# Start-up of layer 0: load order, the shift modulation computed in plain fp32 on TensorE, and its spreading over the first two projection loops

A Trainium2 kernel in Tile, reviewed for correctness before it was run.

## The reference

~~~python
import math
import jax
import jax.numpy as jnp
from jax import lax
import numpy as np
D_MODEL = 1024
BATCH = 1
SEQ = 128
DEPTH = 2
DEC_BATCH = 1
DEC_SEQ = 512
PAST_LEN = 128
GRID_W = 64
ROPE_BASE = 10000.0
EPS = 1e-6
Q_BLOCK = 128
CHUNK = 128
D_FF = 4 * D_MODEL
N_MOD = 6
H_A = 4
NOPE_A = 64
ROPE_A = 32
V_A = 64
Q_RANK = 256
KV_RANK = 128
H_B = 4
DH_B = 32
H_C = 8
P_C = 64
N_C = 64
G_C = 2
CONV_K = 5
D_INNER = H_C * P_C
CONV_DIM = D_INNER + 2 * G_C * N_C
SPLIT_SIZES = (Q_RANK, KV_RANK, ROPE_A, H_B * 2 * DH_B, H_B * 2 * DH_B, H_B * 2 * DH_B, D_INNER, CONV_DIM, 2 * H_C)
D_IN_PROJ = sum(SPLIT_SIZES)
MIX_WIDTH = H_A * V_A + H_B * 2 * DH_B + D_INNER
kernel_name = 'hybrid_mla_diff_ssd_flow_step'
def rmsnorm(x, g):
    xf = x.astype(jnp.float32)
    y = xf * lax.rsqrt(jnp.mean(xf * xf, axis=-1, keepdims=True) + EPS)
    return (y * g.astype(jnp.float32)).astype(x.dtype)
def grid_angles(n_tok, rot_dim):
    n_rows = n_tok // GRID_W
    rows = jnp.repeat(jnp.arange(n_rows, dtype=jnp.float32), GRID_W)
    cols = jnp.tile(jnp.arange(GRID_W, dtype=jnp.float32), n_rows)
    half = rot_dim // 2
    freqs = ROPE_BASE ** (-jnp.arange(0, half, 2, dtype=jnp.float32) / half)
    return rows[:, None] * freqs, cols[:, None] * freqs
def axial_rope(x, ang_r, ang_c):
    half = x.shape[-1] // 2
    extra = (1,) * (x.ndim - 3)
    def rot(xa, ang):
        m = xa.shape[-1] // 2
        cos = jnp.cos(ang).reshape(ang.shape[0], *extra, m)
        sin = jnp.sin(ang).reshape(ang.shape[0], *extra, m)
        x1 = xa[..., :m].astype(jnp.float32)
        x2 = xa[..., m:].astype(jnp.float32)
        return jnp.concatenate([x1 * cos - x2 * sin, x2 * cos + x1 * sin], axis=-1)
    out = jnp.concatenate([rot(x[..., :half], ang_r), rot(x[..., half:], ang_c)], axis=-1)
    return out.astype(x.dtype)
def to_query_blocks(q):
    b, n = q.shape[:2]
    return jnp.moveaxis(q.reshape(b, n // Q_BLOCK, Q_BLOCK, *q.shape[2:]), 1, 0)
def from_query_blocks(o):
    nb, b = o.shape[:2]
    return jnp.moveaxis(o, 0, 1).reshape(b, nb * Q_BLOCK, *o.shape[3:])
def softmax_attention(q, k, v):
    scale = q.shape[-1] ** -0.5
    kf = k.astype(jnp.float32)
    vf = v.astype(jnp.float32)
    def one_block(qb):
        s = jnp.einsum('bqhd,bkhd->bhqk', qb.astype(jnp.float32), kf) * scale
        p = jax.nn.softmax(s, axis=-1)
        return jnp.einsum('bhqk,bkhd->bqhd', p, vf)
    return from_query_blocks(lax.map(one_block, to_query_blocks(q))).astype(v.dtype)
def differential_attention(q, k, v, lam):
    scale = q.shape[-1] ** -0.5
    kf = k.astype(jnp.float32)
    vf = v.astype(jnp.float32)
    def one_block(qb):
        s = jnp.einsum('bqhmd,bkhmd->bmhqk', qb.astype(jnp.float32), kf) * scale
        p = jax.nn.softmax(s, axis=-1)
        w = p[:, 0] - lam * p[:, 1]
        return jnp.einsum('bhqk,bkhd->bqhd', w, vf)
    return from_query_blocks(lax.map(one_block, to_query_blocks(q))).astype(v.dtype)
def diff_lambda(p, layer):
    lam_init = 0.8 - 0.6 * math.exp(-0.3 * layer)
    lq1 = p['diff_lq1'].astype(jnp.float32)
    lk1 = p['diff_lk1'].astype(jnp.float32)
    lq2 = p['diff_lq2'].astype(jnp.float32)
    lk2 = p['diff_lk2'].astype(jnp.float32)
    lam = jnp.exp(jnp.sum(lq1 * lk1)) - jnp.exp(jnp.sum(lq2 * lk2)) + lam_init
    return lam, lam_init
def ssd_scan(x, dt, a_neg, b_in, c_in, h0):
    bsz, n = x.shape[:2]
    nc = n // CHUNK
    rep = H_C // G_C
    xc = x.astype(jnp.float32).reshape(bsz, nc, CHUNK, H_C, P_C)
    bc = jnp.repeat(b_in.astype(jnp.float32), rep, axis=2).reshape(bsz, nc, CHUNK, H_C, N_C)
    cc = jnp.repeat(c_in.astype(jnp.float32), rep, axis=2).reshape(bsz, nc, CHUNK, H_C, N_C)
    dtc = dt.reshape(bsz, nc, CHUNK, H_C)
    a_cum = jnp.cumsum(dtc * a_neg, axis=2)
    seg = a_cum[:, :, :, None, :] - a_cum[:, :, None, :, :]
    lower = jnp.tril(jnp.ones((CHUNK, CHUNK), dtype=bool))[:, :, None]
    decay_in = jnp.exp(jnp.where(lower, seg, -jnp.inf))
    scores = jnp.einsum('bcihn,bcjhn->bcijh', cc, bc) * decay_in
    y_diag = jnp.einsum('bcijh,bcjh,bcjhp->bcihp', scores, dtc, xc)
    decay_end = jnp.exp(a_cum[:, :, -1:, :] - a_cum)
    states = jnp.einsum('bcjhn,bcjh,bcjhp->bchpn', bc, decay_end * dtc, xc)
    chunk_decay = jnp.exp(a_cum[:, :, -1, :])
    def step(h, inp):
        dec, st = inp
        return dec[:, :, None, None] * h + st, h
    h_final, h_prev = lax.scan(step, h0.astype(jnp.float32),
                               (jnp.moveaxis(chunk_decay, 1, 0), jnp.moveaxis(states, 1, 0)))
    h_prev = jnp.moveaxis(h_prev, 0, 1)
    y_off = jnp.einsum('bcihn,bchpn->bcihp', cc, h_prev) * jnp.exp(a_cum)[..., None]
    return (y_diag + y_off).reshape(bsz, n, H_C, P_C), h_final
def dwconv(u, w, bias):
    out = lax.conv_general_dilated(u, w[:, None, :].astype(u.dtype), window_strides=(1,),
                                   padding=[(CONV_K // 2, CONV_K // 2)],
                                   dimension_numbers=('NWC', 'WIO', 'NWC'),
                                   feature_group_count=u.shape[-1])
    return out + bias
def ssm_mixer(z, xbc, dt_raw, p, h0):
    bsz, n = z.shape[:2]
    xbc = jax.nn.silu(dwconv(xbc, p['ssm_conv_w'], p['ssm_conv_b']))
    xs, b_in, c_in = jnp.split(xbc, [D_INNER, D_INNER + G_C * N_C], axis=-1)
    xs = xs.reshape(bsz, n, H_C, P_C)
    b_in = b_in.reshape(bsz, n, G_C, N_C)
    c_in = c_in.reshape(bsz, n, G_C, N_C)
    dt = jax.nn.softplus(dt_raw.astype(jnp.float32).reshape(bsz, n, 2, H_C)
                         + p['ssm_dt_bias'].astype(jnp.float32))
    a_neg = -jnp.exp(p['ssm_A_log'].astype(jnp.float32))
    y_f, h_f = ssd_scan(xs, dt[:, :, 0], a_neg[0], b_in, c_in, h0[:, 0])
    y_b, h_b = ssd_scan(xs[:, ::-1], dt[:, ::-1, 1], a_neg[1], b_in[:, ::-1], c_in[:, ::-1], h0[:, 1])
    y = y_f + y_b[:, ::-1] + p['ssm_D'].astype(jnp.float32)[:, None] * xs.astype(jnp.float32)
    y = y.reshape(bsz, n, D_INNER) * jax.nn.silu(z.astype(jnp.float32))
    y = rmsnorm(y, p['ssm_norm_g']).astype(z.dtype)
    return y, jnp.stack([h_f, h_b], axis=1)
def mla_expand(ckv, krope, p):
    bsz, n = ckv.shape[:2]
    kv = (ckv @ p['w_ukv']).reshape(bsz, n, H_A, NOPE_A + V_A)
    k_nope, v = kv[..., :NOPE_A], kv[..., NOPE_A:]
    k_rope = jnp.broadcast_to(krope[:, :, None, :], (bsz, n, H_A, ROPE_A))
    k = rmsnorm(jnp.concatenate([k_nope, k_rope], axis=-1), p['mla_qk_norm_k'])
    return k, v
def rope_tail(x, ang_r, ang_c):
    return jnp.concatenate([x[..., :NOPE_A], axial_rope(x[..., NOPE_A:], ang_r, ang_c)], axis=-1)
def mixing_sublayer(h, p, layer, ctx):
    bsz, n, _ = h.shape
    offs = np.cumsum(SPLIT_SIZES)[:-1].tolist()
    cq, ckv, krope, dq, dk, dv, z, xbc, dt_raw = jnp.split(h @ p['w_in'], offs, axis=-1)
    q_a = (rmsnorm(cq, p['mla_q_norm_g']) @ p['w_uq']).reshape(bsz, n, H_A, NOPE_A + ROPE_A)
    q_a = rmsnorm(q_a, p['mla_qk_norm_q'])
    ckv = rmsnorm(ckv, p['mla_kv_norm_g'])
    k_a, v_a = mla_expand(ckv, krope, p)
    q_d = rmsnorm(dq.reshape(bsz, n, H_B, 2, DH_B), p['diff_q_norm_g'])
    k_d = rmsnorm(dk.reshape(bsz, n, H_B, 2, DH_B), p['diff_k_norm_g'])
    v_d = dv.reshape(bsz, n, H_B, 2 * DH_B)
    if ctx is None:
        ctx_out = (ckv, krope, k_d.reshape(bsz, n, H_B, 2 * DH_B), v_d)
        h0 = jnp.zeros((bsz, 2, H_C, P_C, N_C), jnp.float32)
    else:
        ckv_c, krope_c, kd_c, vd_c, h0 = ctx
        ang_r, ang_c = grid_angles(n, ROPE_A)
        q_a = rope_tail(q_a, ang_r, ang_c)
        k_a = rope_tail(k_a, ang_r, ang_c)
        q_d = axial_rope(q_d, ang_r, ang_c)
        k_d = axial_rope(k_d, ang_r, ang_c)
        k_ac, v_ac = mla_expand(ckv_c, krope_c, p)
        k_a = jnp.concatenate([k_ac, k_a], axis=1)
        v_a = jnp.concatenate([v_ac, v_a], axis=1)
        k_d = jnp.concatenate([kd_c.reshape(bsz, -1, H_B, 2, DH_B), k_d], axis=1)
        v_d = jnp.concatenate([vd_c, v_d], axis=1)
        ctx_out = None
    o_a = softmax_attention(q_a, k_a, v_a).reshape(bsz, n, H_A * V_A)
    lam, lam_init = diff_lambda(p, layer)
    o_d = differential_attention(q_d, k_d, v_d, lam)
    o_d = (rmsnorm(o_d, p['diff_subln_g']) * (1.0 - lam_init)).reshape(bsz, n, H_B * 2 * DH_B)
    o_c, h_last = ssm_mixer(z, xbc, dt_raw, p, h0)
    out = jnp.concatenate([o_a, o_d, o_c], axis=-1) @ p['w_out']
    if ctx is None:
        return out, (ctx_out[0], ctx_out[1], ctx_out[2], ctx_out[3], h_last)
    return out, None
def trunk_layer(x, mod, p, layer, ctx):
    shift1, scale1, gate1, shift2, scale2, gate2 = jnp.split(mod, N_MOD, axis=-1)
    h = rmsnorm(x, p['norm1_g']) * (1.0 + scale1) + shift1
    mix, ctx_out = mixing_sublayer(h, p, layer, ctx)
    x = x + gate1 * mix
    h = rmsnorm(x, p['norm2_g']) * (1.0 + scale2) + shift2
    u = jnp.square(jax.nn.relu(h @ p['w_ff1']))
    x = x + gate2 * (u @ p['w_ff2'])
    return x, ctx_out
def setup_inputs(seed: int = 0) -> dict:
    key = jax.random.key(seed)
    ks = iter(jax.random.split(key, 40))
    def nrm(shape, scale):
        return jax.random.normal(next(ks), shape, jnp.float32) * scale
    def gain(shape):
        return 1.0 + 0.02 * jax.random.normal(next(ks), shape, jnp.float32)
    dt0 = jnp.exp(jax.random.uniform(next(ks), (DEPTH, 2, H_C), jnp.float32,
                                     minval=math.log(1e-3), maxval=math.log(1e-1)))
    return {
        'x_prompt': nrm((BATCH, SEQ, D_MODEL), 1.0),
        'x_sample': nrm((DEC_BATCH, DEC_SEQ, D_MODEL), 1.0),
        'cache_mla_ckv': nrm((DEC_BATCH, DEPTH, PAST_LEN, KV_RANK), 1.0),
        'cache_mla_krope': nrm((DEC_BATCH, DEPTH, PAST_LEN, ROPE_A), 1.0),
        'cache_diff_k': nrm((DEC_BATCH, DEPTH, PAST_LEN, H_B, 2 * DH_B), 1.0),
        'cache_diff_v': nrm((DEC_BATCH, DEPTH, PAST_LEN, H_B, 2 * DH_B), 1.0),
        'state_ssm': nrm((DEC_BATCH, DEPTH, 2, H_C, P_C, N_C), 0.1),
        'c': nrm((DEC_BATCH, D_MODEL), 1.0),
        'c_ctx': nrm((D_MODEL,), 1.0),
        'norm1_g': gain((DEPTH, D_MODEL)),
        'norm2_g': gain((DEPTH, D_MODEL)),
        'w_ada': nrm((DEPTH, D_MODEL, N_MOD * D_MODEL), D_MODEL ** -0.5),
        'b_ada': nrm((DEPTH, N_MOD * D_MODEL), 0.01),
        'w_in': nrm((DEPTH, D_MODEL, D_IN_PROJ), D_MODEL ** -0.5),
        'w_out': nrm((DEPTH, MIX_WIDTH, D_MODEL), MIX_WIDTH ** -0.5),
        'mla_q_norm_g': gain((DEPTH, Q_RANK)),
        'mla_kv_norm_g': gain((DEPTH, KV_RANK)),
        'w_uq': nrm((DEPTH, Q_RANK, H_A * (NOPE_A + ROPE_A)), Q_RANK ** -0.5),
        'w_ukv': nrm((DEPTH, KV_RANK, H_A * (NOPE_A + V_A)), KV_RANK ** -0.5),
        'mla_qk_norm_q': gain((DEPTH, NOPE_A + ROPE_A)),
        'mla_qk_norm_k': gain((DEPTH, NOPE_A + ROPE_A)),
        'diff_q_norm_g': gain((DEPTH, DH_B)),
        'diff_k_norm_g': gain((DEPTH, DH_B)),
        'diff_lq1': nrm((DEPTH, DH_B), 0.1),
        'diff_lk1': nrm((DEPTH, DH_B), 0.1),
        'diff_lq2': nrm((DEPTH, DH_B), 0.1),
        'diff_lk2': nrm((DEPTH, DH_B), 0.1),
        'diff_subln_g': gain((DEPTH, 2 * DH_B)),
        'ssm_conv_w': nrm((DEPTH, CONV_K, CONV_DIM), CONV_K ** -0.5),
        'ssm_conv_b': nrm((DEPTH, CONV_DIM), 0.01),
        'ssm_A_log': jnp.log(jax.random.uniform(next(ks), (DEPTH, 2, H_C), jnp.float32, minval=1.0, maxval=16.0)),
        'ssm_dt_bias': dt0 + jnp.log(-jnp.expm1(-dt0)),
        'ssm_D': gain((DEPTH, H_C)),
        'ssm_norm_g': gain((DEPTH, D_INNER)),
        'w_ff1': nrm((DEPTH, D_MODEL, D_FF), D_MODEL ** -0.5),
        'w_ff2': nrm((DEPTH, D_FF, D_MODEL), D_FF ** -0.5),
    }
def reference(x_prompt, x_sample, cache_mla_ckv, cache_mla_krope, cache_diff_k, cache_diff_v, state_ssm,
              c, c_ctx, norm1_g, norm2_g, w_ada, b_ada, w_in, w_out, mla_q_norm_g, mla_kv_norm_g,
              w_uq, w_ukv, mla_qk_norm_q, mla_qk_norm_k, diff_q_norm_g, diff_k_norm_g,
              diff_lq1, diff_lk1, diff_lq2, diff_lk2, diff_subln_g, ssm_conv_w, ssm_conv_b,
              ssm_A_log, ssm_dt_bias, ssm_D, ssm_norm_g, w_ff1, w_ff2):
    xp = x_prompt
    xs = x_sample
    ckv_l, krope_l, kd_l, vd_l, st_l = [], [], [], [], []
    for l in range(DEPTH):
        p = dict(norm1_g=norm1_g[l], norm2_g=norm2_g[l], w_in=w_in[l], w_out=w_out[l],
                 mla_q_norm_g=mla_q_norm_g[l], mla_kv_norm_g=mla_kv_norm_g[l], w_uq=w_uq[l], w_ukv=w_ukv[l],
                 mla_qk_norm_q=mla_qk_norm_q[l], mla_qk_norm_k=mla_qk_norm_k[l],
                 diff_q_norm_g=diff_q_norm_g[l], diff_k_norm_g=diff_k_norm_g[l],
                 diff_lq1=diff_lq1[l], diff_lk1=diff_lk1[l], diff_lq2=diff_lq2[l], diff_lk2=diff_lk2[l],
                 diff_subln_g=diff_subln_g[l], ssm_conv_w=ssm_conv_w[l], ssm_conv_b=ssm_conv_b[l],
                 ssm_A_log=ssm_A_log[l], ssm_dt_bias=ssm_dt_bias[l], ssm_D=ssm_D[l], ssm_norm_g=ssm_norm_g[l],
                 w_ff1=w_ff1[l], w_ff2=w_ff2[l])
        mod_ctx = (jax.nn.silu(c_ctx) @ w_ada[l] + b_ada[l])[None, None, :]
        xp, (ckv, krope, kd, vd, st) = trunk_layer(xp, mod_ctx, p, l, None)
        ckv_l.append(ckv)
        krope_l.append(krope)
        kd_l.append(kd)
        vd_l.append(vd)
        st_l.append(st)
        mod_lat = (jax.nn.silu(c) @ w_ada[l] + b_ada[l])[:, None, :]
        xs, _ = trunk_layer(xs, mod_lat, p, l,
                            (cache_mla_ckv[:, l], cache_mla_krope[:, l], cache_diff_k[:, l],
                             cache_diff_v[:, l], state_ssm[:, l]))
    new_mla_ckv = jnp.stack(ckv_l, axis=1)
    new_mla_krope = jnp.stack(krope_l, axis=1)
    new_diff_k = jnp.stack(kd_l, axis=1)
    new_diff_v = jnp.stack(vd_l, axis=1)
    new_ssm_state = jnp.stack(st_l, axis=1)
    return (xp, xs, new_mla_ckv, new_mla_krope, new_diff_k, new_diff_v, new_ssm_state)
_drawn_inputs = setup_inputs
def setup_inputs(seed=0):
    import zlib
    import numpy as np
    out = dict(_drawn_inputs(seed))
    spreads = {}
    factors = {'cache_mla_ckv': 4.675,
     'cache_mla_krope': 8.0,
     'cache_diff_k': 2.774,
     'norm2_g': 2.991,
     'mla_q_norm_g': 8.0,
     'mla_kv_norm_g': 2.99,
     'mla_qk_norm_q': 8.0,
     'mla_qk_norm_k': 8.0,
     'diff_q_norm_g': 8.0,
     'diff_k_norm_g': 2.976,
     'diff_lq1': 8.0,
     'diff_lk1': 8.0,
     'diff_lq2': 4.534,
     'diff_lk2': 5.282,
     'diff_subln_g': 8.0,
     'ssm_conv_b': 3.831,
     'ssm_D': 8.0,
     'ssm_norm_g': 6.142}
    for name, (base, spread) in spreads.items():
        noise = np.random.default_rng([zlib.crc32(name.encode()), seed]).standard_normal(out[name].shape)
        drawn = base * np.exp(spread * noise) if base else spread * noise
        out[name] = jnp.asarray(drawn.astype(out[name].dtype))
    for name, factor in factors.items():
        out[name] = (out[name] * factor).astype(out[name].dtype)
    return out
~~~

## The kernel before

This version passed the check below.

Parts that the change does not touch are left out, as marked.

~~~python
import contextlib
import math
from contextlib import ExitStack
import numpy as np
import concourse.bass as bass
import concourse.bacc as bacc
import concourse.tile as tile
from concourse import mybir
from concourse.bass_utils import run_bass_kernel_spmd
F32 = mybir.dt.float32
F32R = mybir.dt.float32r
AF = mybir.ActivationFunctionType
ALU = mybir.AluOpType
AX = mybir.AxisListType
PSUM = bass.MemoryType.PSUM
MARK = None
P = 128
D = 1024
KD = D // P
NCTX = 128
NLAT = 512
T = NCTX + NLAT
NT = T // P
HT = T // 2
DEPTH = 2
EPS = 1e-6
D_FF = 4096
GRID_W = 64
H_A, NOPE, ROPE, V_A = 4, 64, 32, 64
QK_A = NOPE + ROPE
H_B, DH = 4, 32
H_C, P_C, N_C, G_C, CONV_K = 8, 64, 64, 2, 5
D_INNER = H_C * P_C
C_CQ, C_CKV, C_KR, C_DQ, C_DK, C_DV, C_Z, C_XBC, C_DT = 0, 256, 384, 416, 672, 928, 1184, 1696, 2464
VEC = {}
ROW = {}
# ... lines 37 to 42 left out
NVEC = _table(VEC, [("g1", 8), ("g2", 8), ("bada", 48), ("gq", 2), ("gkv", 1), ("convw", 30), ("convb", 6), ("gsub", 1), ("gssm", 4)])
NROW = _table(ROW, [("qkq", 96), ("qkk", 96), ("dqg", 32), ("dkg", 32), ("lq1", 32), ("lk1", 32), ("lq2", 32),
                    ("lk2", 32), ("alog", 16), ("dtb", 16), ("dd", 8)])
UNIT = {}
# ... lines 47 to 74 left out
NW = _table(UNIT, _units())
SLOT = 576
GW = T + 2
ADA_T = [(0, 4), (0, 5)] + [(1, j) for j in (1, 0, 2, 3, 4, 5)]
NG, NX, NXS = 48, 6, 13
NWR, NWH, NWL = 7, 6, 5
def build(nc, tc, a, ctx):
    vec, act, pool, pe = nc.vector, nc.scalar, nc.gpsimd, nc.tensor
    cp = ctx.enter_context(tc.tile_pool(name="cp", bufs=1))
    sp = ctx.enter_context(tc.tile_pool(name="sp", bufs=1))
    wp = ctx.enter_context(tc.tile_pool(name="wp", bufs=3))
    psp = ctx.enter_context(tc.tile_pool(name="psp", bufs=1, space=PSUM))
    dp = ctx.enter_context(tc.tile_pool(name="dp", bufs=1, space=bass.MemoryType.DRAM))
# ... lines 88 to 90 left out
    @contextlib.contextmanager
    def after(ins):
        with ExitStack() as st_:
            for i_ in ins:
# ... lines 95 to 107 left out
    def G(shape, dt=F32, name="g"):
        assert size(shape) <= GW, shape
        return sp.tile(list(shape), dt, tag="G", name=nm(name), bufs=NG)
    def X(shape, dt=F32, name="t"):
        assert size(shape) <= 648, shape
        return sp.tile(list(shape), dt, tag="X", name=nm(name), bufs=NX)
    def Y(shape, dt=F32, name="t"):
        assert size(shape) <= 512, shape
        return sp.tile(list(shape), dt, tag="Y", name=nm(name), bufs=NXS)
    def S(shape, tag, bufs=2, dt=F32):
        return sp.tile(list(shape), dt, tag=tag, name=nm(tag), bufs=bufs)
    def PA(name="pa"):
        return psp.tile([P, 2, 512], F32, tag="pa", name=nm(name), bufs=2)
    def PB(name="pb"):
        return psp.tile([P, 512], F32, tag="pb", name=nm(name), bufs=3)
    def PF(name="pf"):
        return psp.tile([P, 512], F32, tag="pf", name=nm(name), bufs=1)
    def f(ap):
        return ap.bitcast(F32)
    class Part:
        def __init__(self, gen, n, front=0):
            self.gen, self.n, self.k, self.live, self.front = gen, n, 0, True, front
        def step(self):
            try:
                with ahead(self.front):
# ... lines 133 to 161 left out
    masksr = cp.tile([P, 5, P], F32R, name="masksr")
    identr = cp.tile([P, P], F32R, name="identr")
    ident, ones = f(identr), f(masksr[:, 4])
    never = cp.tile([P, 2, P], F32R, name="never")
    blk2 = cp.tile([P, 2], F32, name="blk2")
    kinds = cp.tile([P, 13], F32, name="kinds")
    vecs = cp.tile([P, DEPTH, NVEC], F32, name="vecs")
    sc = cp.tile([P, KD, 2], F32, name="sc")
    sct = cp.tile([P, KD, 2], F32, name="sct")
# ... lines 171 to 173 left out
    xsave = dp.tile([P, KD, T], F32, name="xsave")
    def load_x(src, k, q=nc.sync):
        x[k] = G([P, T], name="x")
        q.dma_start(x[k], src[:, k])
    pool.memset(ones, 1.0)
    mhalf = cp.tile([P, 32], F32, name="mhalf")
    pool.memset(mhalf, -0.5)
    M_LF, M_LB, M_SF, M_SB = range(4)
    def V(l, name, i=0, n=1):
        o = VEC[name][0] + i
        return vecs[:, l, o:o + n]
    act.activation(out=sct, in_=sc, func=AF.Tanh, scale=0.5)
    vec.scalar_tensor_tensor(out=sct, in0=sct, scalar=1.0, in1=sc, op0=ALU.add, op1=ALU.mult)
    vec.tensor_scalar_mul(sc, sct, 0.5)
    def rsqrt(v, n):
        r = S([P, n], f"r{n}", 4)
        pool.tensor_tensor(out=r, in0=v, in1=mhalf[:, :n], op=ALU.pow)
        return r
    def raw_weights(l, name, h):
        off, n = UNIT[name]
        n //= 2
        raw = wp.tile([P, SLOT], F32, tag="wr", name=nm("wr"), bufs=NWR)
        nc.sync.dma_start(raw[:, :n], a["W"][l, :, off + h * n:off + (h + 1) * n])
        return raw
    class Sliced:
        def __init__(self, W, i, w, part, off=0):
            self.W, self.i, self.w, self.part, self.off = W, i, w, part, off
        def __getitem__(self, key):
            c0 = self.off + (key[1].start or 0)
            if key[1].stop is None:
                return Sliced(self.W, self.i, self.w, self.part, c0)
            h, c = divmod(c0, self.w)
            return self.W.half(self.i + h)[self.part][:, c:c + key[1].stop - (key[1].start or 0)]
    class Weights:
        def __init__(self, l, names, ahead, raws={}):
            self.l, self.names, self.ahead, self.raws, self.made = l, names, ahead, raws, []
        def half(self, i):
            end = min(i + 1 + self.ahead, 2 * len(self.names))
            while len(self.made) < end:
                n, h = self.names[len(self.made) // 2], len(self.made) % 2
                w = UNIT[n][1] // 2
                raw = self.raws[n][h] if h < len(self.raws.get(n, ())) else raw_weights(self.l, n, h)
                hi = wp.tile([P, SLOT], F32R, tag="wh", name=nm("wh"), bufs=NWH)
                lo = wp.tile([P, SLOT], F32R, tag="wl", name=nm("wl"), bufs=NWL)
                act.copy(out=hi[:, :w], in_=raw[:, :w])
                (pool if n in ON_POOL else vec).tensor_tensor(out=lo[:, :w], in0=raw[:, :w], in1=f(hi[:, :w]), op=ALU.subtract)
                self.made.append((hi, lo))
            return self.made[i]
        def __call__(self, name):
            i = self.names.index(name)
            return [Sliced(self, 2 * i, UNIT[name][1] // 2, part) for part in range(2)]
    def evac_split(hi, lo, src):
        act.copy(out=hi, in_=src)
        vec.tensor_tensor(out=lo, in0=src, in1=f(hi), op=ALU.subtract)
    def halves(ps):
        return [(ps[:, h, :HT], slice(h * HT, (h + 1) * HT)) for h in range(2)]
    def fm(outs, hi, lo, xh, xl, ks, first, last):
        for i, k in enumerate(ks):
            wh, wl = hi[:, i * P:(i + 1) * P], lo[:, i * P:(i + 1) * P]
            for w, xx, s, e in ((wh, xh, k == first, False), (wh, xl, False, False), (wl, xh, False, k == last)):
                for o, ts in outs:
                    pe.matmul(o, w, xx[k][:, ts], start=s, stop=e)
    def fm_unit(hi, lo, xh, xl, cut=None):
        ps = PA("fm")
        fm((cut or halves)(ps), hi, lo, xh, xl, range(KD), 0, KD - 1)
        return ps
    PIECES = ((0, 0, 128, 0, 0), (0, 128, 320, 128, 1), (1, 0, 320, 320, 1))
    v2 = lambda t_: t_.rearrange("p (h t) -> p h t", h=2)
    mods = [cp.tile([P, 6, KD, 2], F32, name=f"mod{l}") for l in range(DEPTH)]
    amul = [cp.tile([P, 2, KD, 2], F32, name=f"amul{l}") for l in range(DEPTH)]
    shh = [cp.tile([P, 2, KD, 2], F32R, name=f"shh{l}") for l in range(DEPTH)]
    shl = [cp.tile([P, 2, KD, 2], F32R, name=f"shl{l}") for l in range(DEPTH)]
    def ada_finish(l, j, ps, ms=slice(0, KD)):
        n = ms.stop - ms.start
        b = V(l, "bada", j * 8 + ms.start, n)
        vec.tensor_tensor(out=mods[l][:, j, ms], in0=ps, in1=b.unsqueeze(2).to_broadcast([P, n, 2]), op=ALU.add)
        if j in (1, 4):
            g = V(l, "g1" if j == 1 else "g2", ms.start, n)
            vec.scalar_tensor_tensor(out=amul[l][:, j // 4, ms], in0=mods[l][:, j, ms], scalar=1.0,
                                     in1=g.unsqueeze(2).to_broadcast([P, n, 2]), op0=ALU.add, op1=ALU.mult)
        if j in (0, 3):
            evac_split(shh[l][:, j // 3, ms], shl[l][:, j // 3, ms], mods[l][:, j, ms])
    sch = cp.tile([P, KD, 4], F32R, name="sch")
    scz = cp.tile([P, KD, 4], F32R, name="scz")
    pool.memset(f(scz), 0.0)
    act.copy(out=sch[:, :, 0:2], in_=sc)
    act.copy(out=scz[:, :, 0:2], in_=sc)
    vec.tensor_tensor(out=sch[:, :, 2:4], in0=sc, in1=f(sch[:, :, 0:2]), op=ALU.subtract)
    class AdaPE:
        def __init__(self, l, j, on_pool):
            self.l, self.j, self.n, self.raws, self.on_pool = l, j, 0, [], on_pool
        def fetch(self):
            h = len(self.raws) // KD
            for k in range(KD):
                self.raws.append(G([P, 512], name="war"))
                c = self.j * 1024 + h * 512
                nc.sync.dma_start(self.raws[-1], a["w_ada"][k * P:(k + 1) * P, c:c + 512])
        def step(self, n=1):
            for _ in range(n):
                if self.n == 2 * KD:
                    return
                h, k = divmod(self.n, KD)
                if k == 0:
                    self.ps = PB("adap")
                raw = self.raws[self.n]
                hi, lo = Y([P, 512], F32R, name="wah"), Y([P, 512], F32R, name="wal")
                act.copy(out=hi, in_=raw)
                (pool if self.n in self.on_pool else vec).tensor_tensor(out=lo, in0=raw, in1=f(hi), op=ALU.subtract)
                pe.matmul(self.ps[:4], sch[:, k, :], hi, start=(k == 0), stop=False)
                pe.matmul(self.ps[:4], scz[:, k, :], lo, start=False, stop=(k == KD - 1))
                self.n += 1
                if k == KD - 1:
                    self.half(h)
        def half(self, h):
            pt = PB("adat")
            row = X([4, 512], name="adarow")
            act.copy(out=row, in_=self.ps[:4])
            for m in range(4):
                pe.transpose(pt[:, 4 * m:4 * m + 4], row[:, m * P:(m + 1) * P], ident[:4, :4])
            p4 = pt[:, :16].rearrange("p (m q v) -> p m q v", q=2, v=2)
            sm = S([P, 4, 2], "adah", 2)
            act.copy(out=sm, in_=p4[:, :, 1])
            vec.tensor_tensor(out=sm, in0=p4[:, :, 0], in1=sm, op=ALU.add)
            ada_finish(self.l, self.j, sm, slice(4 * h, 4 * h + 4))
    def ada_rows(items):
        mark("fill")
        row = [[Y([P, 512], name="crow") for _ in range(2)] for _ in range(2)]
        for v in range(2):
            for h in range(2):
                pt = PB("crow")
                for i in range(4):
                    k = 4 * h + i
                    pe.matmul(pt[:, i * P:(i + 1) * P], sc[:, k, v:v + 1].to_broadcast([P, P]), ident, start=True, stop=True)
                act.copy(out=row[v][h], in_=pt)
        units = [(l, j, m, h) for l, j in items for m in range(KD) for h in range(2)]
        def fetch(i):
            l, j, m, h = units[i]
            raw = Y([P, 512], name="wa")
            nc.sync.dma_start(raw, a["w_adaT"][ADA_T.index((l, j)), m, :, h * 512:(h + 1) * 512])
            return raw
        raws = [fetch(0), fetch(1)]
        for i, (l, j, m, h) in enumerate(units):
            if m == 0 and h == 0:
                res = S([P, 2, KD, 2], "adares", 2)
            for v in range(2):
                junk = X([P, 512], name="junk")
                sum_ = res[:, h, m, v:v + 1]
                if 2 * h + v in ROWS_POOL:
                    pool.tensor_tensor(out=junk, in0=raws[i], in1=row[v][h], op=ALU.mult)
                    act.activation(out=junk, in_=junk, func=AF.Copy, accum_out=sum_)
                else:
                    vec.scalar_tensor_tensor(out=junk, in0=raws[i], scalar=1.0, in1=row[v][h], op0=ALU.mult, op1=ALU.mult,
                                             accum_out=sum_)
            if i + 2 < len(units):
                raws.append(fetch(i + 2))
            if h == 1:
                if m == KD - 1:
                    sm = S([P, 8, 2], "adapt", 2)
                    vec.tensor_tensor(out=sm, in0=res[:, 0], in1=res[:, 1], op=ALU.add)
                    ada_finish(l, j, sm)
                yield
                mark("fill")
    def ada_pe(l, j):
        def fetch(m):
            raw = [Y([P, 4, P], name="wa") for _ in range(2)]
            for h in range(2):
                c = j * 1024 + m * P
                nc.sync.dma_start(raw[h], a["w_ada"][h * 512:(h + 1) * 512, c:c + P].rearrange("(k p) c -> p k c", p=P))
            return raw
        raws = [fetch(0)]
        res = S([P, KD, 2], "adapt", 2)
        for m in range(KD):
            mark("fill")
            if m + 1 < KD:
                raws.append(fetch(m + 1))
            ps = PB("adap")
            for k in range(KD):
                pe.matmul(ps[:, 0:2], raws[m][k // 4][:, k % 4], sc[:, k], start=(k == 0), stop=(k == KD - 1))
            act.copy(out=res[:, m], in_=ps[:, 0:2])
            if m == KD - 1:
# ... lines 354 to 363 left out
    class Norm:
        def __init__(self, early=True):
            self.zh, self.zl, self.early = [], [], early
        def square(self, k, eng=pool):
            sq = X([P, T], name="nsq")
            act.activation(out=sq, in_=x[k], func=AF.Square)
            if k == 0:
                self.acc = sq
            else:
                eng.tensor_tensor(out=self.acc, in0=self.acc, in1=sq, op=ALU.add)
        def scaled(self, l, which, k):
            zh, zl = G([P, GW], F32R, name="zh"), G([P, GW], F32R, name="zl")
            for v_, o, n in ((0, 0, NCTX), (1, NCTX, NLAT)):
                xs_, zs = x[k][:, o:o + n], slice(o + 2, o + 2 + n)
                c_ = amul[l][:, which, k, v_:v_ + 1]
                i1 = act.activation(out=zh[:, zs], in_=xs_, func=AF.Copy, scale=c_)
                i2 = vec.scalar_tensor_tensor(out=zl[:, zs], in0=xs_, scalar=c_, in1=f(zh[:, zs]),
                                              op0=ALU.mult, op1=ALU.subtract)
                self.last = (i1, i2)
            for z_, s_ in ((zh, shh), (zl, shl)) if self.early else ():
                pool.tensor_copy(z_[:, 0:2], s_[l][:, which, k])
            self.zh.append(zh)
            self.zl.append(zl)
        def rows(self):
            pss = PB("nss")
            for t in range(NT):
                ts = slice(t * P, (t + 1) * P)
                pe.matmul(pss[:, t:t + 1], self.acc[:, ts], ones[:, 0:1], start=True, stop=True)
            v = S([P, NT], "v5", 2)
            vec.tensor_scalar(out=v, in0=pss[:, :NT], scalar1=1.0 / D, scalar2=EPS, op0=ALU.mult, op1=ALU.add)
            self.r = rsqrt(v, NT)
        def spread(self):
            R = S([P, T], "nR", 1)
            for t0, t1 in ((0, 4), (4, 5)):
                pr = PB("nrb")
                for t in range(t0, t1):
                    o = (t - t0) * P
                    pe.matmul(pr[:, o:o + P], self.r[:, t:t + 1].to_broadcast([P, P]), ident, start=True, stop=True)
                act.copy(out=R[:, t0 * P:t1 * P], in_=pr[:, :(t1 - t0) * P])
            self.R = R
        def out(self, ps):
            fl = ps.rearrange("p h t -> p (h t)")
            t_ = (X if self.early else G)([P, T], name="un")
            vec.tensor_tensor(out=v2(t_), in0=fl[:, 2:1022].rearrange("p (h t) -> p h t", h=2)[:, :, :HT],
                              in1=v2(self.R), op=ALU.mult)
            if not self.early:
                return t_, None
            b = S([P, 2], "bsh", 3)
            act.copy(out=b, in_=ps[:, 0, 0:2])
            return t_, b
    def residual(l, j, m, ps, hs=(0, 1)):
        for h, c0, c1, t0, v in PIECES:
            if h in hs:
                n = c1 - c0
                src = ps[:, h, c0:c1] if len(hs) == 2 else ps[:, c0:c1]
                vec.scalar_tensor_tensor(out=x[m][:, t0:t0 + n], in0=src, scalar=mods[l][:, j, m, v:v + 1],
                                         in1=x[m][:, t0:t0 + n], op0=ALU.mult, op1=ALU.add)
    def zhalves(ps, c=0):
        return [(ps[:, 0, c:HT + 2], slice(c, HT + 2)), (ps[:, 1, :HT], slice(HT + 2, T + 2))]
    def first_units(W, names, nrm, then=None, late=None):
        ps = [PA("fm") for _ in names]
        for k in range(KD):
            with after(nrm.last):
                if k == 4:
                    nrm.rows()
                if k == 5:
                    nrm.spread()
            if k == 6 and then:
                then()
            for n, p_ in zip(names, ps):
                hi, lo = W(n)
                fm(zhalves(p_, 0 if nrm.early else 2), hi[:, k * P:], lo[:, k * P:], nrm.zh, nrm.zl, [k], 0, KD - 1)
            if late:
                with after(nrm.mid):
                    late.step(LATE[k])
        return ps
    def load_rows(l):
        rows = S([P, NROW], "rows", 1)
        nc.sync.dma_start(rows, a["rows"][l])
        return rows
    def mixing(l, nrm, fill, late=None, raws={}):
        scA, scB = QK_A ** -0.5, DH ** -0.5
        W = Weights(l, ["xbc0", "xbc1", "xbc2", "xbc3", "dv0", "dv1", "xbc4", "xbc5"] + ORDER, 0 if late else AHEAD, raws)
        rows = load_rows(l) if l else rows0
        def R(name, i=0, n=None):
            o, m = ROW[name]
            return rows[:, o + i:o + i + (m if n is None else n)]
        mark(f"{l}xbc")
        cw = S([P, 30], "cw", 1)
# ... lines 453 to 493 left out
        fin = lambda: fins.pop(0)()
        hh, hl = [], []
        def normed(k):
            t1 = X([P, T], name="nt")
            hi = G([P, T], F32R, name="hhi")
            lo = G([P, T], F32R, name="hlo")
            for v_, o, n in ((0, 0, NCTX), (1, NCTX, NLAT)):
                sl = slice(o, o + n)
                vec.scalar_tensor_tensor(out=t1[:, sl], in0=x[k][:, sl], scalar=amul[l][:, 0, k, v_:v_ + 1],
                                         in1=nrm.R[:, sl], op0=ALU.mult, op1=ALU.mult)
                b = mods[l][:, 0, k, v_:v_ + 1]
                act.activation(out=hi[:, sl], in_=t1[:, sl], func=AF.Identity, bias=b)
                vec.scalar_tensor_tensor(out=lo[:, sl], in0=t1[:, sl], scalar=b, in1=f(hi[:, sl]),
                                         op0=ALU.add, op1=ALU.subtract)
            hh.append(hi)
            hl.append(lo)
        p2 = first_units(W, ["xbc0", "xbc1"], nrm, None if late else lambda: [normed(k) for k in range(3)], late)
        zs = [nrm.out(p_) for p_ in p2]
        W.ahead = AHEAD
        if late:
            with after(nrm.last):
                late.step(16)
                W.half(4)
            for k in range(3):
                normed(k)
        else:
            xps = [padded(None, z) for z in zs]
        ps = [PA("fm") for _ in range(2)]
        for k in range(KD):
            mark(f"{l}norm1")
            if k >= 3:
                normed(k)
            mark(f"{l}xbc")
            for j in range(2):
                hi, lo = W(f"xbc{2 + j}")
                fm(halves(ps[j]), hi[:, k * P:], lo[:, k * P:], hh, hl, [k], 0, KD - 1)
        if late:
            pb_ = PB("bshp")
            for j in range(2):
                for k in range(KD):
                    w = raws[f"xbc{j}"][k // 4][:, (k % 4) * P:(k % 4 + 1) * P]
                    pe.matmul(pb_[:, 2 * j:2 * j + 2], w, mods[l][:, 0, k], start=(k == 0), stop=(k == KD - 1))
            b = S([P, 4], "bsh4", 1)
            act.copy(out=b, in_=pb_[:, :4])
            zs = [(t_, b[:, 2 * j:2 * j + 2]) for j, (t_, _) in enumerate(zs)]
            xps = [None, None]
        xps += [padded(p_) for p_ in ps]
        mark(f"{l}norm1")
        lam_init = 0.8 - 0.6 * math.exp(-0.3 * l)
        lp = S([P, 2, 32], "lp", 1)
        ls = S([P, 2], "ls", 1)
        le = S([P, 2], "le", 1)
        nlam = S([P, 1], "nlam", 1)
        with after(nrm.last):
            pool.tensor_tensor(out=lp[:, 0], in0=R("lq1"), in1=R("lk1"), op=ALU.mult)
            pool.tensor_tensor(out=lp[:, 1], in0=R("lq2"), in1=R("lk2"), op=ALU.mult)
            vec.tensor_reduce(out=ls, in_=lp, axis=AX.X, op=ALU.add)
            act.activation(out=le, in_=ls, func=AF.Exp)
            vec.tensor_tensor(out=nlam, in0=le[:, 1:2], in1=le[:, 0:1], op=ALU.subtract)
            vec.tensor_scalar(out=nlam, in0=nlam, scalar1=-lam_init, scalar2=None, op0=ALU.add)
        gsub = S([P, 1], "gsub", 1)
# ... lines 555 to 557 left out
        rope = X([P, 2, NT, 32], name="rope")
        nc.sync.dma_start(rope[:, 0], a["ropec"])
        nc.sync.dma_start(rope[:, 1], a["ropes"])
        ropec, ropes = rope[:, 0], rope[:, 1]
        tabs2 = [G([P, 2, 2, NT, 32], name="tabs") for _ in range(2)]
# ... lines 563 to 589 left out
        TP = ((0, 1), (2, 3), (4,))
# ... lines 591 to 773 left out
        def ssd():
            lab = f"{l}ssd"
            mark(lab)
            NB = NT * 16
# ... lines 778 to 1023 left out
            mCl.extend(G([P, T], F32R, name="mCl") for _ in range(4))
            def out(pt, j, src, ts):
                g_ = V(l, "gssm", j)
                act.activation(out=mCh[j][:, ts], in_=src, func=AF.Copy, scale=g_)
# ... lines 1028 to 1152 left out
        KT = [2, 3, 4, 5, 1]
# ... lines 1154 to 1365 left out
        def wo_part(name, per, ks, xh, xl, src, store):
# ... lines 1367 to 1369 left out
            for m in range(KD):
                if m + 1 < KD:
                    load_x(src, m + 1)
                for hf in range(2):
                    mark(lab)
                    hi, lo = W(f"{name}_{m // per}")
                    c = (m % per) * len(ks) * P
                    ps = PF("wo1")
                    fm([(ps[:, :HT], slice(hf * HT, (hf + 1) * HT))], hi[:, c:], lo[:, c:], xh, xl, ks, ks[0], ks[-1])
                    residual(l, 2, m, ps, (hf,))
                    if hf and store:
                        nc.sync.dma_start(xsave[:, m], x[m])
                    yield
        def pace(n):
# ... lines 1384 to 1391 left out
        while (0, 0, 2) not in stacks:
            p_stack.step()
        pace(fills[1])
        weave([ps_ssd], p_b, p_pa, p_stack, fill)
        while not gates_made:
            fill.step()
        done = p_b.k / p_b.n
        p_c = Part(wo_part("woc", 2, range(4), mCh, mCl, a["xT"] if l == 0 else xsave, True), N_WOC / (1 - done))
        p_c.k = done * p_c.n
        weave([p_b, p_pa, p_c], p_stack, fill)
        p_s = Part(sub_all(sub_norm), N_SUB, A_SUB)
        p_a, p_w = Part(att_a(), N_ATTA, A_ATTA), Part(wo_part("wob", 4, range(2, 4), mixh, mixl, xsave, False), N_WO1)
        pace(fills[2])
        weave([p_s], p_a, fill)
        weave([p_a, p_w], fill)
        while fill.live:
            fill.step()
        nrm2 = Norm()
        for h in range(2):
            for mi in range(4):
# ... lines 1412 to 1414 left out
                ps = PA("wo2")
                fm(halves(ps), hi[:, 2 * mi * P:], lo[:, 2 * mi * P:], [mixh[0], mixh[1]], [mixl[0], mixl[1]], range(2), 0, 1)
                residual(l, 2, m, ps)
                mark(f"{l}norm2")
                nrm2.scaled(l, 1, m)
                nrm2.square(m)
        return nrm2
    def sub_all(sub_norm):
        gens = [sub_norm(0), sub_norm(1)]
        for i in range(3):
            for g in gens:
                next(g)
                yield
    N_TAIL = 30
    AHEAD = 1
    FETCHED, AHEADS = 7, 2
    AP1, AP0 = (1, 4), ()
    FILL = (2, 20, 9), (8, .01, 9)
    ROWS_POOL = ()
    CONV_POOL = ()
    ON_POOL = {f"xbc{j}" for j in range(2, 6)} | {"dv0", "dv1"}
    LATE = (0, 0, 0, 0, 2, 4, 5, 5)
    N_STACK = 52
    N_SSD = 34
    N_PROJ = 28
    N_ATTB = 24
    N_PREP = 70
    N_ATTA = 38
    N_WO1 = 28
    N_WOC = 18
    N_SUB = 20
    A_MAX = 0
    A_EXP = 0
    A_SCB = 0
    A_SCA = 0
    A_PT = 0
    A_CMB = 0
    A_ATTB = 0
    A_PREP = 0
    A_STACK = 0
    A_ATTA = 0
    A_SUB = 0
    A_SSD = 0
    PVS = (1, 2, 2, 2)
    PORDER = ("dq", "c", "dk", "z")
    names_of = {"z": ["z00", "z01", "z10", "z11"], "dq": ["dq0", "dq1"], "dk": ["dk0", "dk1"], "c": ["c0", "c1", "c2"]}
    ORDER = [n for w in PORDER for n in names_of[w]] + [f"woc_{m}" for m in range(4)] + ["wob_0", "wob_1", "wo2_0", "wo2_1"]
    class Stream:
        def __init__(self, l):
            self.l, self.src, self.got, self.made, self.k = l, [], [], [], 0
        def raw(self, name, h):
            off, n = UNIT[name]
            n //= 2
            raw = wp.tile([P, SLOT], F32, tag="wr", name=nm("wr"), bufs=NWR)
            nc.sync.dma_start(raw[:, :n], a["W"][self.l, :, off + h * n:off + (h + 1) * n])
            return raw[:, :512]
        def unit(self, name, cost):
            self.src += [(cost, lambda h=h: self.raw(name, h)) for h in range(2)]
        def pair(self, n1, n2):
            box = {}
            def fetch():
                for key, (n, h) in (("11", (n1, 0)), ("21", (n2, 0)), ("22", (n2, 1)), ("12", (n1, 1))):
                    box[key] = self.raw(n, h)
                for key, x0, x1, op in (("S1", "21", "22", ALU.add), ("S2", "S1", "11", ALU.subtract),
                                        ("S3", "11", "21", ALU.subtract), ("S4", "12", "S2", ALU.subtract)):
                    box[key] = Y([P, 512], name="wS")
                    pool.tensor_tensor(out=box[key], in0=box[x0], in1=box[x1], op=op)
            def take(key):
                if not box:
                    fetch()
                return box[key]
            self.src += [(1, lambda key=key: take(key)) for key in ("11", "12", "S2", "S1", "S3", "S4", "22")]
        def split(self):
            raw = self.got[len(self.made)]
            hi = wp.tile([P, SLOT], F32R, tag="wh", name=nm("wh"), bufs=NWH)[:, :512]
            lo = wp.tile([P, SLOT], F32R, tag="wl", name=nm("wl"), bufs=NWL)[:, :512]
            act.copy(out=hi, in_=raw)
            vec.tensor_tensor(out=lo, in0=raw, in1=f(hi), op=ALU.subtract)
            self.made.append((hi, lo))
        def next(self):
            def end(limit):
                n, c = self.k + 1, 0
                while n < len(self.src) and c + self.src[n][0] <= limit:
                    c += self.src[n][0]
                    n += 1
# ... lines 1500 to 1506 left out
    done = []
    def block(out, w, xh, xl, first, last, on=False):
        hi, lo = w
        with after(done):
# ... lines 1511 to 1517 left out
    def expanded(l, nrm, ex):
# ... lines 1519 to 1521 left out
        def normed(k):
# ... lines 1523 to 1528 left out
            return h
        def parts(src, names):
            hi, lo = G([P, T], F32R, name="eh"), G([P, T], F32R, name="el")
            evac_split(hi, lo, src)
# ... lines 1533 to 1548 left out
    def feed_forward(l, nrm, fill):
        W = Stream(l)
# ... lines 1551 to 1568 left out
        def squared(m, ps, uh, ul):
# ... lines 1570 to 1572 left out
            hidden(t_, m, uh, ul)
        def early(uh, ul):
            ps = [PA("fm") for _ in range(2)]
            ws = [[W.next() for _ in range(2)] for _ in range(2)]
# ... lines 1577 to 1587 left out
        def plain(m, uh, ul):
# ... lines 1589 to 1591 left out
            squared(m, ps, uh, ul)
        def pair(ms, uh, ul):
            px, pz, py = PA("ffx")[:, 0, :HT], PB("ffz")[:, :HT], PB("ffy")[:, :HT]
            v1, v2_ = X([P, 2, HT], name="v1"), X([P, 2, HT], name="v2")
            sy = Y([P, HT], name="sy")
            def go(out, n, first):
                block([(out, full)], W.next(), *ex[n], first, True, not first)
            go(px, "B11", True)
            act.copy(out=v1[:, 0], in_=px)
            go(pz, "B21", True)
            vec.tensor_tensor(out=v1[:, 0], in0=v1[:, 0], in1=pz, op=ALU.add)
            go(px, "T2", False)
            act.copy(out=v1[:, 1], in_=px)
            go(py, "T1", True)
            act.copy(out=sy, in_=py)
            go(px, "T3", False)
            vec.tensor_tensor(out=v2_[:, 1], in0=sy, in1=px, op=ALU.add)
            go(py, "B22", False)
            vec.tensor_tensor(out=v1[:, 1], in0=v1[:, 1], in1=py, op=ALU.add)
            go(px, "T4", False)
            act.copy(out=v2_[:, 0], in_=px)
            for v, m in zip((v1, v2_), ms):
                hidden(v.rearrange("p h t -> p (h t)"), m, uh, ul)
        mark(f"{l}ff")
        for q in range(4):
            uh, ul = [None] * 8, [None] * 8
            if q == 0:
                early(uh, ul)
                for m in range(8):
                    mark(f"{l}ff")
                    if m >= 2:
                        plain(m, uh, ul)
                    fill.step()
            else:
                for m in range(4):
                    mark(f"{l}ff")
                    pair((m, m + 4), uh, ul)
                load_x(xsave, 0)
            for m in range(8):
                mark(f"{l}ff")
                if q and m + 1 < KD:
                    load_x(xsave, m + 1)
                if q == 0 and m < 4:
                    next(expand)
                ps = PA("fm")
                for h in range(2):
                    block(halves(ps), W.next(), uh[4 * h:4 * h + 4], ul[4 * h:4 * h + 4], h == 0, h == 1)
                residual(l, 5, m, ps)
                nc.sync.dma_start(a["yT"][:, m] if l == DEPTH - 1 and q == 3 else xsave[:, m], x[m])
                if q == 3:
                    if l + 1 < DEPTH:
                        mark(f"{l + 1}norm1")
                        nxt.scaled(l + 1, 0, m)
                        nxt.square(m)
                if q or m >= 4:
                    fill.step()
        while fill.live:
            fill.step()
        return nxt
    mark("start")
    id_ = X([P, P], name="ident")
    nc.scalar.dma_start(id_, a["ident"])
    first, second = AdaPE(0, 1, AP1), AdaPE(0, 0, AP0)
    raws0 = {"xbc0": [], "xbc1": []}
    for h in range(2):
        first.fetch()
        for n_ in ("xbc0", "xbc1") if h == 0 else ():
            for i in range(2):
                raws0[n_].append(G([P, 512], name="wr0"))
                o = UNIT[n_][0] + i * 512
                nc.sync.dma_start(raws0[n_][i], a["W"][0, :, o:o + 512])
        for k in range(4 * h, 4 * h + 4):
            load_x(a["xT"], k)
        if h == 0:
            rows0 = load_rows(0)
    mk = X([P, 4, P], name="masks")
    nc.sync.dma_start(mk, a["masks"])
    nc.sync.dma_start(blk2, a["blk2"])
    nc.sync.dma_start(kinds, a["kinds"])
    raws0.update({"xbc2": [raw_weights(0, "xbc2", h) for h in range(2)], "xbc3": [raw_weights(0, "xbc3", h) for h in range(NWR - 2)]})
    second.fetch()
    second.fetch()
    nrm = Norm(False)
    act.copy(out=identr, in_=id_)
    first.step(8)
    for k in range(4):
        nrm.scaled(0, 0, k)
        if k == 1:
            last = nrm.last
    with after(last):
        for k in range(4):
            first.step(2)
            nrm.square(k, vec)
    for k in range(4, 8):
        nrm.scaled(0, 0, k)
        nrm.square(k, vec)
        if k == 4:
            nrm.mid = nrm.last
    with after(nrm.last):
        act.copy(out=masksr[:, 0:4, :], in_=mk)
        act.activation(out=never, in_=mk[:, M_SF:M_SB + 1], func=AF.Copy, scale=-1e30)
    for l in range(DEPTH):
        f0 = Part(ada_first() if l == 0 else ada_rows([(1, 3), (1, 4)]), 1)
        n2 = mixing(l, nrm, f0, *((second, raws0) if l == 0 else ()))
        f1 = Part(ada_rows([(0, 5), (1, 1), (1, 0), (1, 2)] if l == 0 else [(1, 5)]), 57)
        nrm = feed_forward(l, n2, f1)
def _pack(w_in, w_uq, w_ukv, w_out, w_ff1, w_ff2):
    def km(w):
        return w.reshape(w.shape[0] // P, P, w.shape[1]).transpose(1, 0, 2)
    out = np.empty((DEPTH, P, NW), np.float32)
    for l in range(DEPTH):
        def put(name, arr):
            o, n = UNIT[name]
            out[l, :, o:o + n] = arr.reshape(P, n)
        wi = km(w_in[l])
        for hf in range(2):
            ks = slice(4 * hf, 4 * hf + 4)
            put(f"dv{hf}", np.concatenate([wi[:, ks, C_DV:C_DV + 256], wi[:, ks, C_DT:C_DT + 16]], axis=2))
            put(f"dq{hf}", wi[:, ks, C_DQ:C_DQ + 256])
# ... lines 1711 to 1780 left out
OUTS = {"yT": (P, KD, T), "o_ckv": (DEPTH, P, P), "o_kr": (DEPTH, P, 32), "o_dk": (DEPTH, P, 256),
# ... lines 1782 to 1788 left out
def program(arrays):
    nc = bacc.Bacc("TRN2", target_bir_lowering=False, num_devices=1, dynamic_dma_scratch_size=1024)
    a = {}
    for name, x in arrays.items():
        a[name] = nc.dram_tensor(f"in_{name}", x.shape, mybir.dt.from_np(x.dtype), kind="ExternalInput").ap()
    for name, shape in OUTS.items():
        a[name] = nc.dram_tensor(f"out_{name}", shape, F32, kind="ExternalOutput").ap()
# ... lines 1796 to 1804 left out
~~~

## The change

The change shortens the start of the first layer. The scale modulation is finished in one run before the norm. The shift modulation drops its hi/lo split and uses fp32 matmuls straight from the loaded weights. Its sixteen steps are queued behind projection matmuls, half in `first_units` and half in the xbc2/xbc3 loop, and the loads are reordered to match first use.

~~~diff
--- before.py
+++ after.py
@@ -231,9 +231,10 @@
         for i, k in enumerate(ks):
             wh, wl = hi[:, i * P:(i + 1) * P], lo[:, i * P:(i + 1) * P]
             for w, xx, s, e in ((wh, xh, k == first, False), (wh, xl, False, False), (wl, xh, False, k == last)):
                 for o, ts in outs:
-                    pe.matmul(o, w, xx[k][:, ts], start=s, stop=e)
+                    mm = pe.matmul(o, w, xx[k][:, ts], start=s, stop=e)
+        return mm
     def fm_unit(hi, lo, xh, xl, cut=None):
         ps = PA("fm")
         fm((cut or halves)(ps), hi, lo, xh, xl, range(KD), 0, KD - 1)
         return ps
@@ -242,17 +243,17 @@
     mods = [cp.tile([P, 6, KD, 2], F32, name=f"mod{l}") for l in range(DEPTH)]
     amul = [cp.tile([P, 2, KD, 2], F32, name=f"amul{l}") for l in range(DEPTH)]
     shh = [cp.tile([P, 2, KD, 2], F32R, name=f"shh{l}") for l in range(DEPTH)]
     shl = [cp.tile([P, 2, KD, 2], F32R, name=f"shl{l}") for l in range(DEPTH)]
-    def ada_finish(l, j, ps, ms=slice(0, KD)):
+    def ada_finish(l, j, ps, ms=slice(0, KD), parts=True):
         n = ms.stop - ms.start
         b = V(l, "bada", j * 8 + ms.start, n)
         vec.tensor_tensor(out=mods[l][:, j, ms], in0=ps, in1=b.unsqueeze(2).to_broadcast([P, n, 2]), op=ALU.add)
         if j in (1, 4):
             g = V(l, "g1" if j == 1 else "g2", ms.start, n)
             vec.scalar_tensor_tensor(out=amul[l][:, j // 4, ms], in0=mods[l][:, j, ms], scalar=1.0,
                                      in1=g.unsqueeze(2).to_broadcast([P, n, 2]), op0=ALU.add, op1=ALU.mult)
-        if j in (0, 3):
+        if j in (0, 3) and parts:
             evac_split(shh[l][:, j // 3, ms], shl[l][:, j // 3, ms], mods[l][:, j, ms])
     sch = cp.tile([P, KD, 4], F32R, name="sch")
     scz = cp.tile([P, KD, 4], F32R, name="scz")
     pool.memset(f(scz), 0.0)
@@ -275,19 +276,28 @@
                 h, k = divmod(self.n, KD)
                 if k == 0:
                     self.ps = PB("adap")
                 raw = self.raws[self.n]
-                hi, lo = Y([P, 512], F32R, name="wah"), Y([P, 512], F32R, name="wal")
-                act.copy(out=hi, in_=raw)
-                (pool if self.n in self.on_pool else vec).tensor_tensor(out=lo, in0=raw, in1=f(hi), op=ALU.subtract)
-                pe.matmul(self.ps[:4], sch[:, k, :], hi, start=(k == 0), stop=False)
-                pe.matmul(self.ps[:4], scz[:, k, :], lo, start=False, stop=(k == KD - 1))
+                if self.on_pool is None:
+                    pe.matmul(self.ps[:2], sc[:, k], raw, start=(k == 0), stop=(k == KD - 1))
+                else:
+                    hi, lo = Y([P, 512], F32R, name="wah"), Y([P, 512], F32R, name="wal")
+                    act.copy(out=hi, in_=raw)
+                    (pool if self.n in self.on_pool else vec).tensor_tensor(out=lo, in0=raw, in1=f(hi), op=ALU.subtract)
+                    pe.matmul(self.ps[:4], sch[:, k, :], hi, start=(k == 0), stop=False)
+                    pe.matmul(self.ps[:4], scz[:, k, :], lo, start=False, stop=(k == KD - 1))
                 self.n += 1
                 if k == KD - 1:
                     self.half(h)
         def half(self, h):
             pt = PB("adat")
             row = X([4, 512], name="adarow")
+            if self.on_pool is None:
+                act.copy(out=row[:2], in_=self.ps[:2])
+                for m in range(4):
+                    pe.transpose(pt[:, 2 * m:2 * m + 2], row[:2, m * P:(m + 1) * P], ident[:2, :2])
+                ada_finish(self.l, self.j, pt[:, :8].rearrange("p (m v) -> p m v", v=2), slice(4 * h, 4 * h + 4), False)
+                return
             act.copy(out=row, in_=self.ps[:4])
             for m in range(4):
                 pe.transpose(pt[:, 4 * m:4 * m + 4], row[:, m * P:(m + 1) * P], ident[:4, :4])
             p4 = pt[:, :16].rearrange("p (m q v) -> p m q v", q=2, v=2)
@@ -423,19 +433,19 @@
     def first_units(W, names, nrm, then=None, late=None):
         ps = [PA("fm") for _ in names]
         for k in range(KD):
             with after(nrm.last):
-                if k == 4:
+                if k == (6 if late else 4):
                     nrm.rows()
-                if k == 5:
+                if k == (7 if late else 5):
                     nrm.spread()
             if k == 6 and then:
                 then()
             for n, p_ in zip(names, ps):
                 hi, lo = W(n)
-                fm(zhalves(p_, 0 if nrm.early else 2), hi[:, k * P:], lo[:, k * P:], nrm.zh, nrm.zl, [k], 0, KD - 1)
+                mm = fm(zhalves(p_, 0 if nrm.early else 2), hi[:, k * P:], lo[:, k * P:], nrm.zh, nrm.zl, [k], 0, KD - 1)
             if late:
-                with after(nrm.mid):
+                with after([mm]):
                     late.step(LATE[k])
         return ps
     def load_rows(l):
         rows = S([P, NROW], "rows", 1)
@@ -511,9 +521,8 @@
         zs = [nrm.out(p_) for p_ in p2]
         W.ahead = AHEAD
         if late:
             with after(nrm.last):
-                late.step(16)
                 W.half(4)
             for k in range(3):
                 normed(k)
         else:
@@ -525,9 +534,12 @@
                 normed(k)
             mark(f"{l}xbc")
             for j in range(2):
                 hi, lo = W(f"xbc{2 + j}")
-                fm(halves(ps[j]), hi[:, k * P:], lo[:, k * P:], hh, hl, [k], 0, KD - 1)
+                mm = fm(halves(ps[j]), hi[:, k * P:], lo[:, k * P:], hh, hl, [k], 0, KD - 1)
+            if late and k < 4:
+                with after([mm]):
+                    late.step(2)
         if late:
             pb_ = PB("bshp")
             for j in range(2):
                 for k in range(KD):
@@ -1427,14 +1439,14 @@
                 yield
     N_TAIL = 30
     AHEAD = 1
     FETCHED, AHEADS = 7, 2
-    AP1, AP0 = (1, 4), ()
+    AP1, AP0 = (1, 4, 9, 12), None
     FILL = (2, 20, 9), (8, .01, 9)
     ROWS_POOL = ()
     CONV_POOL = ()
     ON_POOL = {f"xbc{j}" for j in range(2, 6)} | {"dv0", "dv1"}
-    LATE = (0, 0, 0, 0, 2, 4, 5, 5)
+    LATE = (0, 0, 0, 0, 0, 2, 3, 3)
     N_STACK = 52
     N_SSD = 34
     N_PROJ = 28
     N_ATTB = 24
@@ -1652,42 +1664,33 @@
     id_ = X([P, P], name="ident")
     nc.scalar.dma_start(id_, a["ident"])
     first, second = AdaPE(0, 1, AP1), AdaPE(0, 0, AP0)
     raws0 = {"xbc0": [], "xbc1": []}
-    for h in range(2):
-        first.fetch()
-        for n_ in ("xbc0", "xbc1") if h == 0 else ():
-            for i in range(2):
-                raws0[n_].append(G([P, 512], name="wr0"))
-                o = UNIT[n_][0] + i * 512
-                nc.sync.dma_start(raws0[n_][i], a["W"][0, :, o:o + 512])
-        for k in range(4 * h, 4 * h + 4):
+    first.fetch()
+    first.fetch()
+    rows0 = load_rows(0)
+    for i in range(2):
+        for k in range(2 * i, 2 * i + 2):
             load_x(a["xT"], k)
-        if h == 0:
-            rows0 = load_rows(0)
+        for n_ in ("xbc0", "xbc1"):
+            raws0[n_].append(G([P, 512], name="wr0"))
+            o = UNIT[n_][0] + i * 512
+            nc.sync.dma_start(raws0[n_][i], a["W"][0, :, o:o + 512])
+    for k in range(4, KD):
+        load_x(a["xT"], k)
+    second.fetch()
+    raws0.update({n_: [raw_weights(0, n_, h) for h in range(2)] for n_ in ("xbc2", "xbc3")})
+    second.fetch()
     mk = X([P, 4, P], name="masks")
     nc.sync.dma_start(mk, a["masks"])
     nc.sync.dma_start(blk2, a["blk2"])
     nc.sync.dma_start(kinds, a["kinds"])
-    raws0.update({"xbc2": [raw_weights(0, "xbc2", h) for h in range(2)], "xbc3": [raw_weights(0, "xbc3", h) for h in range(NWR - 2)]})
-    second.fetch()
-    second.fetch()
     nrm = Norm(False)
     act.copy(out=identr, in_=id_)
-    first.step(8)
-    for k in range(4):
-        nrm.scaled(0, 0, k)
-        if k == 1:
-            last = nrm.last
-    with after(last):
-        for k in range(4):
-            first.step(2)
-            nrm.square(k, vec)
-    for k in range(4, 8):
+    first.step(16)
+    for k in range(KD):
         nrm.scaled(0, 0, k)
         nrm.square(k, vec)
-        if k == 4:
-            nrm.mid = nrm.last
     with after(nrm.last):
         act.copy(out=masksr[:, 0:4, :], in_=mk)
         act.activation(out=never, in_=mk[:, M_SF:M_SB + 1], func=AF.Copy, scale=-1e30)
     for l in range(DEPTH):
~~~

## The check

The check is the build for the chip, then a run in the instruction-level simulator with its race detector on. The run must end, and the outputs must be finite and agree with the reference within bounds. The ways it can end:

A. it passes
B. a data race: two accesses to the same memory (SBUF, PSUM or DRAM) that nothing orders, a PSUM bank conflict among them
C. a semaphore race: a wait that different increments can meet, or an increment or clear that is not ordered with a wait and can change what the wait sees
D. deadlock or hang: instructions wait on each other for ever, whether the build finds the cycle, the simulator stops, or the run times out
E. NaN or inf turns up in an output or on the way
F. wrong values: finite, but they differ from the reference by more than the check allows
G. a read of memory that was never written or still holds another tile's data, or an access out of bounds
H. the build refuses the kernel: no space, an operand or instruction that the hardware rules do not allow, or a check of the builder such as low-precision accumulation
I. the chip stops the program with an error

## The review, before the run

**Shift values against their readers (highest risk).** `normed(k)` reads `mods[l][:, 0, k, ...]`, which `second` now produces later.
- `LATE = (0, 0, 0, 0, 0, 2, 3, 3)` sums to 8, so `half(0)` runs at the end of `first_units` and fills k = 0..3.
- `normed(0..2)` follow it, and `normed(3)` runs at k = 3 of the next loop. All four lie in that half.
- `late.step(2)` at k = 0..3 gives the other 8 steps, so `half(1)` is traced at the end of trip 3.
- `normed(4)` comes on the next trip. The "bshp" matmuls, which read all eight columns, come after the loop.

Every write precedes its read in code order, so Tile orders them. The removed `late.step(16)` was a no-op before (2+4+5+5 = 16) and is not needed now.

**Skipped split.** `parts=False` leaves `shh[0][:, 0]` and `shl[0][:, 0]` unwritten. The visible reader is `Norm.scaled`, only when `self.early`. Layer 0's first norm is `Norm(False)`, and its `zhalves(..., 2)` skips columns 0:2. The norm2 index is 1, and layer 1's entries come from `ada_rows` with the default `parts=True`.

**G slots (48).** The loads take 16 + 8 + 4 + 16 = 44, as before.
- `zh`/`zl` of k = 0, 1 take the last four. The later ones reuse `first`'s 16, already consumed because `scaled` needs `amul`.
- After `first_units`, the live tiles are x 8, wr0 4, second half 8, `un` 2 and at most 16 `hhi`/`hlo`, which is 38.

**PB slots (3).** The order is adap, nss, nrb, nrb, adat, adap, adat, bshp.
- While adap is held, nss and the first nrb take the other two slots.
- The second nrb waits for the DVE read of nss. adat waits at most for an ACT copy into `R`.
- Neither release depends on the held adap.

**New edges.** `after([mm])` ties only TensorE work of a step behind a matmul already traced. That matmul needs `zh`/`zl` in `first_units`, and in the second loop `normed` values from earlier steps only, so these edges and the data needs alone form no cycle. `fm` returns `mm` after its loop with non-empty `ks`. `nrm.mid` and `last` have no remaining visible user.

**wr, wh, wl.**
- `range(NWR - 2)` loaded five xbc3 pieces, of which `h` selects only 0 and 1. The new code loads two, so wr holds 4 of 7.
- wh and wl see the same sequence. At most five wl tiles (indices 4..8) are needed together.

**X and Y.** id_, mk, two rows, the accumulator and one square fill six X slots. id_ and the rows free without needing later X tiles. `second` takes no Y tiles any more.

**fp32 path.**
- `sc[:, k]` is [128, 2] and `raw` is [128, 512]. The output is two rows by one bank, the limit in the Trainium skill's TensorE page.
- Each accumulation owns its PB bank, starts at k = 0 and stops at k = 7.
- `row[:2]` is the only part written and the only part read.
- The four transposes fill `pt[:, :8]` exactly, and the view `(m v)` matches `mods[:, 0, ms]`.
- The add reads one PSUM input, which the skill's PSUM page allows. Full fp32 loses no accuracy against the split.

**Other checks, safe.** `AP1` indices 9 and 12 are within 16 steps, and `None` never reaches `in self.on_pool`. `rows0`, `x[0..7]` and the four wr0 pieces are all loaded with unchanged offsets. Layer 1 still uses trips 4 and 5 for `rows` and `spread`.

**Least trusted place.** The half of `second` deferred past `normed(0..3)`, together with the three PB slots it shares with `rows` and `spread`. The counts close with no slack trip: `half(1)` ends exactly one trip before its first reader. Some lines are hidden, so an unseen reader of `shh[0][:, 0]` remains a small risk.

A 0.92, B 0.01, C 0.005, D 0.025, E 0.005, F 0.01, G 0.01, H 0.01, I 0.005.

Forecast: A.

## The result

The version passed the check. It also gave the right result on a Trainium2 chip.

## Which parts matter

Each of these was run through the same check:

- the change without its part at lines 1436 to 1689 (from `LATE = (0, 0, 0, 0, 2, 4, 5, 5)`) of the kernel before: passed the check

## Why

**Shift columns before their readers.** `normed(k)` reads `b = mods[l][:, 0, k, v_:v_ + 1]`, and `second` writes those columns four at a time.
- `LATE = (0, 0, 0, 0, 0, 2, 3, 3)` gives 8 steps inside `first_units`. `half(0)` is therefore traced at k = 7 there and fills columns 0..3 before `normed(0..2)`.
- The next loop adds 2 steps at each of k = 0..3, 8 more. `half(1)` is traced at the end of trip 3, after `normed(3)` and before `normed(4)`.
- The "bshp" matmuls, which read all eight columns, come after the loop.

Each write precedes its read in code order, so Tile orders the pair. With a `LATE` sum of 7, `half(0)` would move to trip 0 of the second loop, after `normed(0..2)`, and columns never written would be read. Ending the steps at trip 4 instead of trip 3 would leave column 4 unwritten for `normed(4)`. Both slips are counted here and not run.

**What the partial run shows.** It kept the fp32 path, the new `fm` return, the later `rows` and `spread`, and the `after([mm])` edges. It went back to the old `LATE`, load order and norm start-up. There the sum is 2+4+5+5 = 16, so all of `second` ends inside `first_units` and the later `late.step(2)` calls return at once. It passed, so the fp32 path and the edges hold under both schedules. It does not test the split of steps across the two loops; the full version's pass does.

**Skipped split.** `if j in (0, 3) and parts:` leaves `shh[0][:, 0]` and `shl[0][:, 0]` unwritten. `Norm.scaled` copies them only `if self.early`, and layer 0's first norm is `Norm(False)`, whose matmuls start at column 2. The check does not pass with a read of memory that was never written (G), and the version passed, so no hidden line carries those bytes into an output. Building that norm with `early` true would read them (not run).

**PB, three slots.** In code order: adap, nss, two nrb, adat, adap, adat, bshp. While the first adap is open, nss and the first nrb take the other two slots. For a slot, the second nrb needs only the DVE read of nss, and adat at most an ACT copy into `R`. Neither slot release waits for adap to finish; adat's transposes do, through `row`.

**G, 48 slots.** The loads take 16 + 8 + 4 + 16 = 44, so none of these loads waits for a G slot. `zh`/`zl` of k = 0, 1 fill the last four. Those of k = 2, 3 need four slots, and the first half of `first` frees eight. Those of k = 4..7 need `amul` columns written by `half(1)`, by which time all sixteen are consumed.

**Edges.** `mm` is traced before the steps queued behind it, and it needs no result of those steps, so these edges and the data needs alone form no cycle. The read of `nrm.mid` and its assignment were removed together. Removing only the assignment would have failed in Python while the kernel was traced (not run).

**Numbers.** `sc` and `raw` are both F32, each group has its own PB bank, and it starts at k = 0 and stops at k = 7. The four transposes fill columns 0..7 of `pt`, and the `(m v)` view reads exactly those. Only `row[:2]` is written and read.

**Not settled.** Neither run gives a time, so whether the start became shorter is not shown. Neither shows how the later `rows` and `spread`, or the edges, behave one at a time.

## On a chip

A simulator pass alone leaves open how the real engines overlap; the Trainium skill's PSUM page, for example, says that colliding accesses to a bank raise an error and can return wrong data. Here the version is reported to have given the right result on a Trainium2 chip, which answers that question for the result of what was run there. How many runs that covers, and whether the start became faster, is not shown.

## The review in hindsight

The forecast was right. The step that decided it was counting both schedules against their readers: 8 steps inside `first_units`, then 2 steps at each of four trips, so that `half(1)` is traced one trip before `normed(4)`. The PB list and the G sum of 44 closed the slot risks. The remaining doubt, an unseen reader of `shh[0][:, 0]`, concerned lines that are left out, and the pass answers it for anything that reaches an output.

One reason was looser than it should be. The review says the later `zh`/`zl` tiles reuse `first`'s sixteen slots, "already consumed because `scaled` needs `amul`". For k = 2, 3 the needed `amul` columns come from `half(0)`, which vouches for only eight of the sixteen. Eight are enough for the four tiles needed there, so the conclusion stands.

## What to carry to other kernels

When a computation is cut into steps and spread over later loops, add up the steps and find the trip where each piece of the result is written, then compare it with the first trip that reads that piece. When a write is skipped on a new path, list every reader of that buffer and the condition under which it reads. When a slow accumulation stays open across other work, list the PSUM tiles of its tag in code order and check that no slot release depends on the open one.
